# A change to a kernel

A Trainium2 kernel in Tile. Each change is traced through the code before it is run; then its result is given, and at the end why.

## The reference

~~~python
import jax, jax.numpy as jnp
from jax import lax
import numpy as np
D_MODEL = 2048
BATCH = 1
SEQ = 512
DEPTH = 1
D_RWKV = D_MODEL // 2
D_POOL = D_MODEL - D_RWKV
HEAD_SIZE = 64
N_HEADS = D_RWKV // HEAD_SIZE
DECAY_LORA = 64
ICLR_LORA = 64
VRES_LORA = 32
POOL_WINDOWS = (2, 4, 8, 16)
N_POOL_GROUPS = len(POOL_WINDOWS)
POOL_GROUP_DIM = D_POOL // N_POOL_GROUPS
D_PLE = 256
N_SHIFT = 3 * D_RWKV + DECAY_LORA + ICLR_LORA
N_IN = N_SHIFT + D_RWKV + 2 * D_POOL
RMS_EPS = 1e-6
GN_EPS = 64e-5
KK_EPS = 1e-12
kernel_name = "hybrid_rwkv7_multiscale_pool_trunk"
def rms_norm(x, g):
    xf = x.astype(jnp.float32)
    y = xf * lax.rsqrt(jnp.mean(xf * xf, axis=-1, keepdims=True) + RMS_EPS)
    return (y * g.astype(jnp.float32)).astype(x.dtype)
def token_shift(s):
    return jnp.pad(s, ((0, 0), (1, 0), (0, 0)))[:, :-1]
def wkv7_scan(r, w, k, v, kk, a):
    B, T, H, N = r.shape
    def step(S, inp):
        r_t, w_t, k_t, v_t, kk_t, a_t = inp
        sa = jnp.einsum('bhvk,bhk->bhv', S, -kk_t)
        S = (S * w_t[:, :, None, :]
             + sa[..., None] * (kk_t * a_t)[:, :, None, :]
             + v_t[..., None] * k_t[:, :, None, :])
        y_t = jnp.einsum('bhvk,bhk->bhv', S, r_t)
        return S, y_t
    xs = tuple(jnp.moveaxis(t, 1, 0) for t in (r, w, k, v, kk, a))
    S0 = jnp.zeros((B, H, N, N), jnp.float32)
    _, ys = lax.scan(step, S0, xs)
    return jnp.moveaxis(ys, 0, 1)
def head_group_norm(y, w, b):
    B, T, H, N = y.shape
    mean = jnp.mean(y, axis=-1, keepdims=True)
    var = jnp.mean(jnp.square(y - mean), axis=-1, keepdims=True)
    yn = (y - mean) * lax.rsqrt(var + GN_EPS)
    return yn.reshape(B, T, H * N) * w.astype(jnp.float32) + b.astype(jnp.float32)
def causal_multiscale_pool(u):
    B, T, _ = u.shape
    ug = u.astype(jnp.float32).reshape(B, T, N_POOL_GROUPS, POOL_GROUP_DIM)
    c = jnp.cumsum(ug, axis=1)
    pos = jnp.arange(1, T + 1, dtype=jnp.float32)
    means = []
    for g, win in enumerate(POOL_WINDOWS):
        cg = c[:, :, g]
        prev = jnp.pad(cg, ((0, 0), (win, 0), (0, 0)))[:, :T]
        cnt = jnp.minimum(pos, jnp.float32(win))
        means.append((cg - prev) / cnt[None, :, None])
    mean = jnp.stack(means, axis=2)
    return mean - ug
def setup_inputs(seed: int = 0) -> dict:
    key = jax.random.key(seed)
    ks = jax.random.split(key, 24)
    f32 = jnp.float32
    nrm = lambda k, s, sc: jax.random.normal(k, s, f32) * sc
    L = DEPTH
    return {
        "x": nrm(ks[0], (BATCH, SEQ, D_MODEL), 1.0),
        "p": nrm(ks[1], (DEPTH, BATCH, SEQ, D_PLE), 1.0),
        "norm_g": 1.0 + nrm(ks[2], (L, D_MODEL), 0.02),
        "w_in": nrm(ks[3], (L, D_MODEL, N_IN), D_MODEL ** -0.5),
        "mu": jax.random.uniform(ks[4], (L, N_SHIFT), f32),
        "w0": jax.random.uniform(ks[5], (L, D_RWKV), f32, minval=-6.0, maxval=1.0),
        "w_up": nrm(ks[6], (L, DECAY_LORA, D_RWKV), 0.1 * DECAY_LORA ** -0.5),
        "a0": nrm(ks[7], (L, D_RWKV), 0.1),
        "a_up": nrm(ks[8], (L, ICLR_LORA, D_RWKV), 0.1 * ICLR_LORA ** -0.5),
        "v0": nrm(ks[9], (L - 1, D_RWKV), 0.1),
        "v_down": nrm(ks[10], (L - 1, D_RWKV, VRES_LORA), D_RWKV ** -0.5),
        "v_up": nrm(ks[11], (L - 1, VRES_LORA, D_RWKV), 0.5 * VRES_LORA ** -0.5),
        "k_k": 0.85 + nrm(ks[12], (L, D_RWKV), 0.02),
        "k_a": 1.0 + nrm(ks[13], (L, D_RWKV), 0.02),
        "r_k": nrm(ks[14], (L, N_HEADS, HEAD_SIZE), 0.1),
        "ln_w": 1.0 + nrm(ks[15], (L, D_RWKV), 0.02),
        "ln_b": nrm(ks[16], (L, D_RWKV), 0.01),
        "w_pool": nrm(ks[17], (L, N_POOL_GROUPS, POOL_GROUP_DIM, POOL_GROUP_DIM), POOL_GROUP_DIM ** -0.5),
        "pool_scale": 0.5 + nrm(ks[18], (L, D_POOL), 0.05),
        "w_out": nrm(ks[19], (L, D_MODEL, D_MODEL), D_MODEL ** -0.5),
        "w_ple": nrm(ks[20], (L, D_PLE, D_MODEL), D_PLE ** -0.5),
        "w_pg": nrm(ks[21], (L, D_MODEL, D_MODEL), D_MODEL ** -0.5),
        "b_pg": nrm(ks[22], (L, D_MODEL), 0.01),
        "final_g": 1.0 + nrm(ks[23], (D_MODEL,), 0.02),
    }
def reference(x, p, norm_g, w_in, mu, w0, w_up, a0, a_up, v0, v_down, v_up, k_k, k_a, r_k,
              ln_w, ln_b, w_pool, pool_scale, w_out, w_ple, w_pg, b_pg, final_g):
    B, T, _ = x.shape
    dt = x.dtype
    f32 = jnp.float32
    v_first = None
    o1 = D_RWKV
    o2 = 2 * D_RWKV
    o3 = 3 * D_RWKV
    o4 = o3 + DECAY_LORA
    for i in range(DEPTH):
        h = rms_norm(x, norm_g[i])
        z = jnp.einsum('btd,dn->btn', h, w_in[i])
        zs = z[..., :N_SHIFT]
        g_rwkv = z[..., N_SHIFT:N_SHIFT + D_RWKV]
        u = z[..., N_SHIFT + D_RWKV:N_SHIFT + D_RWKV + D_POOL]
        g_pool = z[..., N_SHIFT + D_RWKV + D_POOL:]
        zs = zs + (token_shift(zs) - zs) * mu[i]
        r = zs[..., :o1]
        k = zs[..., o1:o2]
        v = zs[..., o2:o3]
        wd = zs[..., o3:o4]
        ad = zs[..., o4:]
        w_loglog = -jax.nn.softplus(-(w0[i] + jnp.tanh(wd) @ w_up[i])) - 0.5
        decay = jnp.exp(-jnp.exp(w_loglog.astype(f32)))
        a = jax.nn.sigmoid(a0[i] + ad @ a_up[i])
        if i == 0:
            v_first = v
        else:
            nu = jax.nn.sigmoid(v0[i - 1] + (v @ v_down[i - 1]) @ v_up[i - 1])
            v = v + (v_first - v) * nu
        kk = (k * k_k[i]).astype(f32).reshape(B, T, N_HEADS, HEAD_SIZE)
        kk = kk / jnp.maximum(jnp.linalg.norm(kk, axis=-1, keepdims=True), KK_EPS)
        k = k * (1.0 + (a - 1.0) * k_a[i])
        rh = r.astype(f32).reshape(B, T, N_HEADS, HEAD_SIZE)
        kh = k.astype(f32).reshape(B, T, N_HEADS, HEAD_SIZE)
        vh = v.astype(f32).reshape(B, T, N_HEADS, HEAD_SIZE)
        ah = a.astype(f32).reshape(B, T, N_HEADS, HEAD_SIZE)
        wh = decay.reshape(B, T, N_HEADS, HEAD_SIZE)
        y = wkv7_scan(rh, wh, kh, vh, kk, ah)
        y = head_group_norm(y, ln_w[i], ln_b[i])
        bonus = jnp.sum(rh * kh * r_k[i].astype(f32), axis=-1, keepdims=True) * vh
        y_rwkv = (y + bonus.reshape(B, T, D_RWKV)).astype(dt) * jax.nn.silu(g_rwkv)
        d = causal_multiscale_pool(u).astype(dt)
        y_pool = jnp.einsum('btgc,gcd->btgd', d, w_pool[i]).reshape(B, T, D_POOL)
        y_pool = y_pool * pool_scale[i] * jax.nn.silu(g_pool)
        y_mix = jnp.concatenate([y_rwkv, y_pool], axis=-1)
        x = x + jnp.einsum('btc,cd->btd', y_mix, w_out[i])
        gate = jax.nn.sigmoid(jnp.einsum('btd,de->bte', x, w_pg[i]) + b_pg[i])
        x = x + gate * jnp.einsum('btq,qd->btd', p[i], w_ple[i])
    return rms_norm(x, final_g)
_drawn_inputs = setup_inputs
def setup_inputs(seed=0):
    import zlib
    import numpy as np
    out = dict(_drawn_inputs(seed))
    spreads = {}
    factors = {'norm_g': 3.573,
     'w_up': 52.104,
     'a0': 3.607,
     'a_up': 3.809,
     'k_k': 200.0,
     'k_a': 7.509,
     'ln_w': 64.0,
     'ln_b': 200.0,
     'pool_scale': 21.985,
     'b_pg': 200.0,
     'final_g': 23.773,
     'p': 8.0,
     'w_ple': 8.0,
     'w_pg': 8.0}
    for name, (base, spread) in spreads.items():
        noise = np.random.default_rng([zlib.crc32(name.encode()), seed]).standard_normal(out[name].shape)
        drawn = base * np.exp(spread * noise) if base else spread * noise
        out[name] = __import__('jax').numpy.asarray(drawn.astype(out[name].dtype))
    for name, factor in factors.items():
        out[name] = (out[name] * factor).astype(out[name].dtype)
    return out
~~~

## The kernel

This version passes the check below. Parts that the changes do not touch are left out, as marked.

~~~python
import math
from contextlib import ExitStack
import concourse.bass as bass
import concourse.tile as tile
from concourse import mybir
from concourse.masks import make_identity
from concourse._compat import with_exitstack
F32 = mybir.dt.float32
F32R = mybir.dt.float32r
I32 = mybir.dt.int32
AF = mybir.ActivationFunctionType
ALU = mybir.AluOpType
P = 128
T = 512
D = 2048
KT = D // P
NT = T // P
DR = 1024
NJ = DR // P
LORA = 64
C = 64
NCH = T // C
DPLE = 256
WINDOWS = (2, 4, 8, 16)
O_R, O_K, O_V, O_L, O_G = 0, DR, 2 * DR, 3 * DR, 3 * DR + 128
O_U, O_GP = O_G + DR, O_G + 2 * DR
KAPPA = math.exp(-0.5)
CK = 4
@with_exitstack
def trunk_kernel(ctx: ExitStack, tc: tile.TileContext, x, p, norm_g, w_in, mu, w0, w_up, a0, a_up,
                 k_k, k_a, r_k, ln_w, ln_b, w_pool, pool_scale, w_out, w_ple, w_pg, b_pg, final_g, out):
    nc = tc.nc
    PSUM = bass.MemoryType.PSUM
    x, p, w_in, w_out, w_ple, w_pg = x[0], p[0, 0], w_in[0], w_out[0], w_ple[0], w_pg[0]
    out = out[0]
    cst = ctx.enter_context(tc.tile_pool(name="cst", bufs=1))
    dram = ctx.enter_context(tc.tile_pool(name="dram", bufs=2, space=bass.MemoryType.DRAM))
    wp = ctx.enter_context(tc.tile_pool(name="wp", bufs=4))
    hp = ctx.enter_context(tc.tile_pool(name="hp", bufs=1))
    s2 = ctx.enter_context(ExitStack())
    psA = s2.enter_context(tc.tile_pool(name="psA", bufs=2, space=PSUM))
    psM = s2.enter_context(tc.tile_pool(name="psM", bufs=3, space=PSUM))
    sx = ctx.enter_context(ExitStack())
    xp = sx.enter_context(tc.tile_pool(name="xp", bufs=4))
    psX = sx.enter_context(tc.tile_pool(name="psX", bufs=3, space=PSUM))
    xs = []
    def load_x(tt, parts):
        xt = xp.tile([P, D], F32, name=f"xt{tt}", tag="xt")
        w_ = D // parts
        for i in range(parts):
            nc.sync.dma_start(out=xt[:, i * w_:(i + 1) * w_], in_=x[tt * P:(tt + 1) * P, i * w_:(i + 1) * w_])
        xs.append(xt)
    load_x(0, 4)
    ngr = xp.tile([KT, P], F32, name="ngr", bufs=1)
    nc.sync.dma_start(out=ngr, in_=norm_g[0].rearrange("(r c) -> r c", c=P))
    load_x(1, 4)
    epsr = cst.tile([P, 1], F32, name="epsr")
    nc.gpsimd.memset(epsr, 1e-6)
    warm = cst.tile([P, 1], F32, name="warm")
    nc.scalar.activation(warm, epsr, AF.Sqrt)
    ident = cst.tile([P, P], F32, name="ident")
    make_identity(nc, ident)
    def keep_if(ap, pattern, cmp, base, mult, fill=0.0):
        nc.gpsimd.affine_select(out=ap, in_=ap, pattern=pattern, compare_op=cmp, fill=fill,
                                base=base, channel_multiplier=mult)
    blkf = xp.tile([P, P], F32, name="blkf", bufs=1)
# ... lines 67 to 69 left out
    blk = cst.tile([P, P], F32R, name="blk")
    nc.vector.tensor_copy(blk, blkf)
    seg = cst.tile([P, T], F32, name="seg")
    nc.gpsimd.memset(seg, 1.0)
    nc.gpsimd.memset(seg.rearrange("p (c t) -> p c t", t=C)[:, :, 0:1], 0.0)
    msk = cst.tile([P, 3, C], F32, name="msk")
# ... lines 76 to 80 left out
    i32 = cst.tile([P, 8, 32], F32, name="i32")
# ... lines 82 to 89 left out
    for n_, _, r_ in names:
        col[n_] = nr
        nr += r_
    prow = xp.tile([nr, P], F32, name="prow", bufs=1)
    prm = cst.tile([P, nr], F32, name="prm")
    ngc = cst.tile([P, KT], F32, name="ngc")
    dprm = cst.tile([P, 25 + 9 * 8], F32, name="dprm")
    def pc(n_, i):
        return prm[:, col[n_] + i:col[n_] + i + 1]
    def dp(o, i):
        return dprm[:, o + i:o + i + 1]
    hhi = hp.tile([P, KT, T], F32R, name="hhi", tag="ahi")
    hlo = hp.tile([P, KT, T], F32R, name="hlo", tag="alo")
    def wsplit(src, kt, n, nm):
        raw = wp.tile([P, kt, n], F32, name=f"raw_{nm}", tag="raw")
        nc.sync.dma_start(out=raw, in_=src)
        hi = wp.tile([P, kt, n], F32R, name=f"whi_{nm}", tag="whi")
        lo = wp.tile([P, kt, n], F32R, name=f"wlo_{nm}", tag="wlo")
        nc.scalar.copy(hi, raw)
        nc.vector.tensor_tensor(lo, raw, hi.bitcast(F32), ALU.subtract)
        return hi, lo
    def split(hi, lo, src):
        c_ = nc.scalar.copy(hi, src)
        nc.vector.tensor_tensor(lo, src, hi.bitcast(F32), ALU.subtract)
        return c_
    def rsqrt(y, v, t):
        nc.vector.tensor_scalar(y.bitcast(I32), v.bitcast(I32), -0.5, float(0x5F3759DF), ALU.mult, ALU.add)
        nc.vector.tensor_scalar(v, v, -0.5, None, ALU.mult)
        for _ in range(3):
            if v.shape[-1] * v.shape[1] == 1:
                nc.vector.scalar_tensor_tensor(t, y, v, y, ALU.mult, ALU.mult)
            else:
                nc.vector.tensor_tensor(t, y, v, ALU.mult)
                nc.vector.tensor_tensor(t, t, y, ALU.mult)
            nc.vector.scalar_tensor_tensor(y, t, 1.5, y, ALU.add, ALU.mult)
    pin = [False]
    def mm(*a, **k):
        i = nc.tensor.matmul(*a, **k)
        return tc.keep_in_program_order(i) if pin[0] else i
    def tr(*a):
        i = nc.tensor.transpose(*a)
        return tc.keep_in_program_order(i) if pin[0] else i
    def mm3(ps, wh, wl, xh, xl, first, last):
        mm(ps, wh, xh, start=first, stop=False)
        mm(ps, wh, xl, start=False, stop=False)
        return mm(ps, wl, xh, start=False, stop=last)
    plan, ready = [], {}
    def plan_cols(c0, nm):
        for c in range(KT // CK):
            plan.append((nm, c, w_in[c * CK * P:(c + 1) * CK * P, c0:c0 + P].rearrange("(k p) n -> p k n", p=P), CK, P))
    def chunk(nm, c, ahead=2):
        while (nm, c) not in ready or ahead > 0:
            if (nm, c) in ready:
                ahead -= 1
            if not plan:
                break
            n_, c_, src, kt, w_ = plan.pop(0)
            if (n_, c_) not in ready:
                ready[n_, c_] = wsplit(src, kt, w_, f"{n_}_{c_}")
        return ready.pop((nm, c))
    yd = dram.tile([KT, P, T], F32, name="yd", bufs=1)
    LORD = (2, "l", "l", "l", "l", 3)
# ... lines 152 to 154 left out
    EC = 512
# ... lines 156 to 164 left out
    pled = dram.tile([T, D], F32, name="pled", bufs=1)
# ... lines 166 to 185 left out
    def load_l():
        n_, c_, src, kt, w_ = plan.pop(0)
        raw = wp.tile([P, kt, w_], F32, name=f"raw_{n_}_{c_}", tag="raw")
        nc.sync.dma_start(out=raw, in_=src)
        lraw.append(raw)
# ... lines 191 to 195 left out
    for n_, src, r_ in names:
        flat = src[0].rearrange("h n -> (h n)") if n_ == "r_k" else src[0]
        nc.sync.dma_start(out=prow[col[n_]:col[n_] + r_, :], in_=flat.rearrange("(r c) -> r c", c=P))
    WPOS, SPOS = (5, 7, 9, 11), (5, 10)
    def stats(tt, parts=2):
        w_ = D // parts
        ss = xp.tile([P, parts], F32, name=f"ss{tt}", tag="ss")
        for i in range(parts):
            cs = slice(i * w_, (i + 1) * w_)
            junk = xp.tile([P, w_], F32, name=f"junk{tt}_{i}", tag=f"junk{i % 2}", bufs=2)
# ... lines 206 to 210 left out
        rs = xp.tile([P, 1], F32, name=f"rs{tt}", tag="rs")
# ... lines 212 to 221 left out
    pt = psM.tile([P, T], F32, name="pt_prm", tag="m")
# ... lines 223 to 225 left out
    zl = psA.tile([P, T], F32, name="zl", tag="acc")
    def half(hf):
        return slice(256 * hf, 256 * hf + 256)
    def xt_half(hf, d):
        hc = half(hf)
        pt = (psM, psX)[d % 2].tile([P, T], F32, name=f"pt_h{hf}_{d}", tag="mx"[d % 2])
        for i in range(2):
            src = xs[2 * hf + i][:, d * P:(d + 1) * P]
            nc.tensor.transpose(pt[:, i * P:(i + 1) * P], src, ident)
        nc.scalar.activation(hhi[:, d, hc], pt[:, 0:256], AF.Copy, scale=ngc[:, d:d + 1])
        nc.vector.scalar_tensor_tensor(hlo[:, d, hc], pt[:, 0:256], ngc[:, d:d + 1], hhi[:, d, hc].bitcast(F32),
                                       ALU.mult, ALU.subtract)
    def z_half(hf, d):
        hc = half(hf)
        wh, wl = wl_[d // CK]
        mm3(zl[:, hc], wh[:, d % CK, :], wl[:, d % CK, :], hhi[:, d, hc], hlo[:, d, hc], d == 0, d == KT - 1)
    wl_ = []
    for d in range(KT):
        xt_half(0, d)
        if d in WPOS:
            c = len(wl_)
            wh = wp.tile([P, CK, P], F32R, name=f"whi_l_{c}", tag="whi")
            wl = wp.tile([P, CK, P], F32R, name=f"wlo_l_{c}", tag="wlo")
# ... lines 249 to 257 left out
    pt = psM.tile([P, T], F32, name="pt_prm", tag="m")
# ... lines 259 to 262 left out
    for g, win in enumerate(WINDOWS):
        t_ = cst.tile([P, win], F32, name=f"rc{g}")
# ... lines 265 to 267 left out
    def derived(o, n_, cnt, m_, a_):
        nc.vector.tensor_scalar(dprm[:, o:o + cnt], prm[:, col[n_]:col[n_] + cnt], m_, a_, ALU.mult, ALU.add)
# ... lines 270 to 280 left out
    pp = spp.enter_context(tc.tile_pool(name="pp", bufs=2))
    s2a = ctx.enter_context(ExitStack())
    rw = s2a.enter_context(tc.tile_pool(name="rw", bufs=1))
    psS = s2a.enter_context(tc.tile_pool(name="psS", bufs=1, space=PSUM))
    psY = s2a.enter_context(tc.tile_pool(name="psY", bufs=2, space=PSUM))
    pin[0] = True
    wab = {}
    def load_ab(j):
        jc = slice(j * P, (j + 1) * P)
        w2 = []
        for nm, src in (("u", w_up), ("a", a_up)):
            raw = rw.tile([P, P], F32, name=f"{nm}r{j}", tag=f"l{nm}r")
            for h in range(2):
                nc.scalar.dma_start(out=raw[64 * h:64 * h + 64, :], in_=src[0, :, jc])
            w2.append((raw, rw.tile([P, P], F32R, name=f"{nm}s{j}", tag=f"l{nm}s")))
        wab[j] = w2
    load_ab(0)
    sbd = [rw.tile([P, P], F32, name=f"sbd{i}") for i in range(2)]
    zsp = [rw.tile([P, P], F32, name=f"zs{i}") for i in range(2)]
    uaz = [rw.tile([P, P], F32R, name=f"uaz{i}") for i in range(2)]
# ... lines 301 to 304 left out
    def shifted(ps, dst, mi):
        nc.scalar.activation(dst, ps, AF.Copy, scale=dp(0, mi))
        nc.vector.scalar_tensor_tensor(dst[:, 1:T], ps[:, 0:T - 1], pc("mu", mi), dst[:, 1:T], ALU.mult, ALU.add)
    def silu2(ps, dst):
        nc.scalar.activation(dst, ps, AF.Tanh, scale=0.5)
        nc.vector.scalar_tensor_tensor(dst, dst, 1.0, ps, ALU.add, ALU.mult)
    la = rw.tile([P, T], F32, name="la", tag="t", bufs=4)
    shifted(zl, la, 24)
    nc.scalar.activation(la[0:64, :], la[0:64, :], AF.Tanh)
    lal = rw.tile([P, T], F32R, name="lal")
    hh = []
    for nm, rows in (("u", slice(0, 64)), ("a", slice(64, 128))):
        dup = rw.tile([P, T], F32, name=f"dup_{nm}", tag="t", bufs=4)
        for h in range(2):
            nc.scalar.dma_start(out=dup[64 * h:64 * h + 64, :], in_=la[rows, :])
        t_ = rw.tile([P, T], F32R, name=f"{nm}hh")
# ... lines 321 to 326 left out
    def zcols(ps, nm):
        for c in range(KT // CK):
            wh, wl = chunk(nm, c)
            for k in range(CK):
                kk = c * CK + k
                mm3(ps, wh[:, k, :], wl[:, k, :], hhi[:, kk, :], hlo[:, kk, :], kk == 0, kk == KT - 1)
                place[0] = 3 * (kk + 1)
                yield 3
    def pool_unit(n):
        g, i = n // 4, n % 2
        win = WINDOWS[g]
        ps = psA.tile([P, T], F32, name=f"zb{n}", tag="acc")
        yield from zcols(ps, f"b{n}")
        if n % 4 < 2:
            u_ = pp.tile([P, T], F32, name=f"u{n}", tag="u")
# ... lines 342 to 344 left out
            while w_ < win:
                n_ = pp.tile([P, T], F32, name=f"sw{n}_{w_}", tag="sw")
# ... lines 347 to 351 left out
            if i == 0:
                dhl[g] = (pp.tile([P, 2, T], F32R, name=f"dh{g}", tag="dh", bufs=1),
                          pp.tile([P, 2, T], F32R, name=f"dl{g}", tag="dl", bufs=1))
# ... lines 355 to 358 left out
        sgp = pp.tile([P, T], F32, name=f"sgp{n}", tag="sgp", bufs=1)
        silu2(ps, sgp)
        pq = psM.tile([P, T], F32, name=f"pp{n}", tag="m")
# ... lines 362 to 369 left out
    def embed_unit(ec):
        ws = [chunk(f"e{ec}_{k}", 0) for k in range(2)]
        for tt in range(NT):
            ts_ = slice(tt * P, (tt + 1) * P)
            pq = (psA, psM)[tt % 2].tile([P, EC], F32, name=f"pple{ec}_{tt}", tag=("acc", "m")[tt % 2])
# ... lines 375 to 382 left out
            t_ = pp.tile([P, EC], F32, name=f"ple{ec}_{tt}", tag=("u", "sw")[tt % 2])
# ... lines 384 to 386 left out
    def stream():
        for kind, nm, j in jobs:
# ... lines 389 to 394 left out
            if kind == "p":
                for k in range(2):
                    pt = psM.tile([P, T], F32, name=f"ppt{k}", tag="m")
                    for tt in range(NT):
                        tr(pt[:, tt * P:(tt + 1) * P], pn[0][:, tt, k * P:(k + 1) * P], ident)
                    a_ = rw.tile([P, T], F32R, name=f"phi{k}", tag=("sk", "sr")[k], bufs=2)
                    b_ = rw.tile([P, T], F32R, name=f"plo{k}", tag=("sv", "sg")[k], bufs=2)
# ... lines 402 to 405 left out
            ps = psA.tile([P, T], F32, name=f"z{nm}{j}", tag="acc")
            yield from zcols(ps, f"{nm}{j}")
            t_ = rw.tile([P, T], F32, name=f"s{nm}{j}", tag=f"s{nm}", bufs=2)
# ... lines 409 to 415 left out
    def pump(n):
        debt[0] += n
        while debt[0] > 0:
            c = next(big, None)
            if c is None:
                debt[0] = 0
                return
            debt[0] -= c
    def pump_to(n):
        debt[0] += n
        unit, half = sum(HC), HC[2]
        off = (place[0] + debt[0]) % unit
        debt[0] += min((-off, half - off, unit - off), key=abs)
        pump(0)
    def need(nm, j):
        while (nm, j) not in zt:
            if next(big, None) is None:
                assert (nm, j) in zt
        return zt[nm, j]
    pws, kks, late = {}, {}, [None]
    H1, H2, H3, H4, H5, HE = 6, 12, 20, 8, 13, 40
    def decay_and_rate(j):
        (ur, us), (ar_, as_) = wab.pop(j)
        for raw, st, z_, lo, hi in ((ur, us, uaz[0], slice(64, 128), slice(0, 64)),
                                    (ar_, as_, uaz[1], slice(0, 64), slice(64, 128))):
            nc.scalar.copy(st, raw)
            nc.scalar.copy(z_[hi, :], raw[hi, :])
            nc.vector.tensor_tensor(st[lo, :], raw[lo, :], st[lo, :].bitcast(F32), ALU.subtract)
        ps = psM.tile([P, T], F32, name=f"pu{j}", tag="m")
        mm(ps, us, uhh, start=True, stop=False)
        mm(ps, uaz[0], lal, start=False, stop=True)
        sig = rw.tile([P, T], F32, name=f"sig{j}", tag="t", bufs=4)
        nc.scalar.activation(sig, ps, AF.Tanh, scale=0.5, bias=dp(81, j))
        nc.vector.tensor_scalar(sig, sig, 0.5, 0.5, ALU.mult, ALU.add)
        nc.vector.tensor_tensor_scan(sig, seg, sig, 0.0, ALU.mult, ALU.add)
        pw = rw.tile([P, NCH, C + 1], F32, name=f"pw{j}", tag="pw", bufs=2)
        ipw = rw.tile([P, NCH, C], F32, name=f"ipw{j}", tag="ipw")
        nc.gpsimd.memset(pw[:, :, 0:1], 1.0)
        sig3 = sig.rearrange("p (c t) -> p c t", t=C)
        nc.scalar.activation(pw[:, :, 1:C + 1], sig3, AF.Exp, scale=-KAPPA)
        nc.scalar.activation(ipw, sig3, AF.Exp, scale=KAPPA)
        ps = psM.tile([P, T], F32, name=f"pa{j}", tag="m")
        mm(ps, as_, ahh, start=True, stop=False)
        mm(ps, uaz[1], lal, start=False, stop=True)
        tha = rw.tile([P, T], F32, name=f"tha{j}", tag="tha")
        nc.scalar.activation(tha, ps, AF.Tanh, scale=0.5, bias=dp(25, j))
        pws[j] = (pw, ipw, tha)
    st_ = {}
    def prepare_key(j):
        k_ = need("k", j)
        kk = rw.tile([P, T], F32, name=f"kk{j}", tag="kk")
        nc.scalar.activation(kk, k_, AF.Square, scale=pc("k_k", j))
        kqh = rw.tile([P, T], F32R, name=f"kqh{j}", tag="t", bufs=4)
        kql = rw.tile([P, T], F32R, name=f"kql{j}", tag="t", bufs=4)
        split(kqh, kql, kk)
        kks[j] = (kk, kqh, kql)
    def norm_key(j):
        kk, kqh, kql = kks[j]
        ps = psM.tile([P, T], F32, name=f"pss{j}", tag="m")
        mm(ps, blk, kqh, start=True, stop=False)
        mm(ps, blk, kql, start=False, stop=True)
        late[0] = nc.vector.tensor_scalar(kk, ps, 1e-24, None, ALU.max)
    def scale_key(j):
        k_, kk = need("k", j), kks[j][0]
        nc.vector.reciprocal(kk, kk)
        nc.vector.scalar_tensor_tensor(kk, k_, pc("k_k", j), kk, ALU.mult, ALU.mult)
        kks[j] = kk
    def prepare(j):
        k_, r_, v_ = need("k", j), need("r", j), need("v", j)
        pw, ipw, tha = pws.pop(j)
        kk = kks.pop(j)
        if j + 1 < NJ:
            load_ab(j + 1)
        ar = rw.tile([P, NCH // 2, 4, C], F32, name=f"ar{j}", tag="ar", bufs=2)
        bk = rw.tile([P, NCH // 2, 4, C], F32, name=f"bk{j}", tag="bk")
        k4 = kk.rearrange("p (q c t) -> p q c t", c=2, t=C)
        pw4 = pw.rearrange("p (q c) t -> p q c t", c=2)
        i4 = ipw.rearrange("p (q c) t -> p q c t", c=2)
        kp = rw.tile([P, T], F32, name=f"kp{j}", tag="kp")
        nc.vector.tensor_scalar(kp, tha, dp(33, j), dp(41, j), ALU.mult, ALU.add)
        nc.vector.tensor_tensor(kp, kp, k_, ALU.mult)
        nc.vector.tensor_scalar(tha, tha, 0.5, 0.5, ALU.mult, ALU.add)
        nc.vector.tensor_tensor(ar[:, :, 0::3, :], r_.rearrange("p (q c t) -> p q c t", c=2, t=C),
                                pw4[:, :, :, 1:C + 1], ALU.mult)
        nc.vector.tensor_tensor(bk[:, :, 0::3, :], kp.rearrange("p (q c t) -> p q c t", c=2, t=C), i4, ALU.mult)
        nc.vector.scalar_tensor_tensor(ar[:, :, 1:3, :], k_.rearrange("p (q c t) -> p q c t", c=2, t=C), dp(89, j),
                                       pw4[:, :, :, 0:C], ALU.mult, ALU.mult)
        nc.vector.tensor_tensor(kk, kk, tha, ALU.mult)
        nc.vector.tensor_tensor(bk[:, :, 1:3, :], k4, i4, ALU.mult)
        nc.vector.scalar_tensor_tensor(kp, r_, dp(49, j), kp, ALU.mult, ALU.mult)
        kph = rw.tile([P, T], F32R, name=f"kph{j}", tag="t", bufs=4)
        kpl = rw.tile([P, T], F32R, name=f"kpl{j}", tag="t", bufs=4)
        split(kph, kpl, kp)
        bkd = dram.tile([P, NCH * P], F32, name=f"bkd{j}", tag="bkd")
        nc.sync.dma_start(out=bkd, in_=bk.rearrange("p q s c -> p (q s c)"))
        st_[j] = dict(pw=pw, ar=ar, bk=bk, bkd=bkd, v_=v_, kp=(kph, kpl))
    bkn = rw.tile([P, NCH, P], F32, name="bkn")
    def turn_key(j, hf):
        cs = slice(4 * hf, 4 * hf + 4)
        nc.vector.transpose(bkn[:, cs, :].rearrange("p c (b k) -> p (c b) k", k=32),
                            st_[j]["bg"][:, cs, :, :].rearrange("p c b k -> p (c b) k"))
    def scores(j):
        ar, bk, v_ = (st_[j][n_] for n_ in ("ar", "bk", "v_"))
        kph, kpl = st_[j].pop("kp")
        mt = rw.tile([P, 2, 8, 2, C], F32, name=f"mt{j}", tag="mt", bufs=2)
        pm = [[psM.tile([P, T], F32, name=f"pm{j}_{par}0", tag="m"),
               psY.tile([P, T], F32, name=f"pm{j}_{par}1", tag="y")] for par in range(2)]
        for par in range(2):
            for q in range(4):
                for h in range(2):
                    rows = slice(64 * h, 64 * h + 64)
                    mm(pm[par][h][:, q * P:(q + 1) * P], bk[rows, q, 2 * par:2 * par + 2, :],
                       ar[rows, q, 2 * par:2 * par + 2, :], start=True, stop=True)
        for par in range(2):
# ... lines 530 to 533 left out
        ps = psM.tile([P, T], F32, name=f"pbo{j}", tag="m")
        mm(ps, blk, kph, start=True, stop=False)
        mm(ps, blk, kpl, start=False, stop=True)
        bv = rw.tile([P, T], F32, name=f"bv{j}", tag="bv", bufs=2)
        nc.vector.tensor_tensor(bv, ps, v_, ALU.mult)
        nd = dram.tile([2, 2, 8, 32, 32], F32, name=f"nd{j}", tag="nd")
        for par in range(2):
# ... lines 541 to 546 left out
        for i in range(2):
            t_ = rw.tile([P, 16, 32], F32, name=f"n32{j}_{i}", tag=("kk", "kp")[i])
            n_ = nc.sync.dma_start(out=t_, in_=nd[:, :, :, 16 * i:16 * i + 16, :].rearrange(
                "a b u r c -> (a b u) r c").unsqueeze(0).to_broadcast([4, 32, 16, 32]))
            nb.append(t_)
        bg = rw.tile([P, NCH, 4, 32], F32, name=f"bg{j}", tag="bk")
        with tc.issue_after(n_.ins):
            for q in range(4):
                nc.sync.dma_start(out=bg[32 * q:32 * q + 32],
                                  in_=st_[j]["bkd"].rearrange("(b k) (c q i) -> q k c b i", b=4, q=4, i=32)[q])
        st_[j].update(mt=mt, nb=nb, bv=bv, bg=bg)
    def invert(j):
        nb = st_[j].pop("nb")
        xw = rw.tile([P, 8, 32], F32, name=f"xw{j}", tag="xw")
        tm = rw.tile([P, 8, 32], F32, name=f"tm{j}", tag="tm")
        for s in range(31):
            n_, w_ = s // 4 + 1, 31 - s
            xin = i32 if s == 0 else xw
            nc.vector.tensor_tensor(tm[:, 0:n_, 0:w_], xin[:, 0:n_, s:s + 1].to_broadcast([P, n_, w_]),
                                    nb[s // 16][:, s % 16:s % 16 + 1, s + 1:32].to_broadcast([P, n_, w_]), ALU.mult)
            if s == 0:
                nc.gpsimd.tensor_copy(xw, i32)
            nc.vector.tensor_tensor(xw[:, 0:n_, s + 1:32], xw[:, 0:n_, s + 1:32], tm[:, 0:n_, 0:w_], ALU.add)
            yield
        xd = dram.tile([2, 2, 8, 8, 4, 32], F32, name=f"xd{j}", tag="xd")
        for q in range(4):
            nc.sync.dma_start(out=xd[:, :, :, :, q, :].rearrange("a b u i c -> (a b u) i c"),
                              in_=xw[32 * q:32 * q + 32])
        x1 = rw.tile([P, 8, C], F32, name=f"x1{j}", tag="x1", bufs=2)
        nc.gpsimd.memset(x1, 0.0)
        for par in range(2):
            pb = 64 * (1 - par)
            for b in range(2):
                nc.sync.dma_start(out=x1[pb + 32 * b:pb + 32 * b + 32, :, 32 * b:32 * b + 32],
                                  in_=xd[par, b].rearrange("u i q c -> (i q) u c"))
        st_[j]["x1"] = x1
    def gather(j):
        d = st_[j]
        v_, mt = d.pop("v_"), d["mt"]
        if j + 1 < NJ:
            prepare_key(j + 1)
            decay_and_rate(j + 1)
        uv = rw.tile([P, NCH, P], F32, name=f"uv{j}", tag="uv")
        ps = psY.tile([P, T], F32, name=f"pv{j}", tag="y")
        for tt in range(NT):
            tr(ps[:, tt * P:(tt + 1) * P], v_[:, tt * P:(tt + 1) * P], ident)
        pv = ps.rearrange("p (t c) -> p t c", c=P)
        nc.scalar.copy(uv[0:64, 0::2, :], pv[0:64])
        nc.scalar.copy(uv[64:128, 1::2, :], pv[64:128])
        if j == 0:
            turn_key(0, 0)
            turn_key(0, 1)
        pump(H4)
        d.update(uv=uv)
        if j + 1 < NJ:
            norm_key(j + 1)
        pump(H5)
        pump(HX)
        x1 = d["x1"]
        def units(fn):
            for u in range(8):
                for par in range(2):
                    fn(u, par, 64 * (1 - par))
        y1 = rw.tile([P, 8, 32], F32, name=f"y1{j}", tag="tm")
        with tc.issue_after(late[0].ins):
            yt = [nc.vector.transpose(y1[pb:pb + 32], x1[pb:pb + 32, :, 0:32]) for pb in (0, 64)]
        if j + 1 < NJ:
            with tc.issue_after(yt[0].ins), tc.issue_after(yt[1].ins):
                scale_key(j + 1)
        ps3 = psM.tile([P, 8, 32], F32, name=f"pq2{j}", tag="m")
        units(lambda u, par, pb: mm(ps3[pb + 32:pb + 64, u, :],
                                                  mt[pb:pb + 32, par, u, 1 - par, 32:64],
                                                  y1[pb:pb + 32, u, :], start=True, stop=True,
                                                  tile_position=(pb, pb + 32)))
        q2t = rw.tile([P, 8, 32], F32, name=f"q2{j}", tag="xw")
        with tc.high_priority(offset=HP):
            for pb in (0, 64):
                nc.scalar.copy(q2t[pb + 32:pb + 64], ps3[pb + 32:pb + 64])
        psv = psM.tile([P, 8, C], F32, name=f"pmv{j}", tag="m")
        units(lambda u, par, pb: mm(psv[pb:pb + 64, u, :], mt[64 - pb:128 - pb, par, u, 1 - par, :],
                                    uv[64 - pb:128 - pb, 2 * (u // 2) + par, 64 * (u % 2):64 * (u % 2) + 64],
                                    start=True, stop=True))
        ps4 = psM.tile([P, 8, 32], F32, name=f"px2{j}", tag="m")
        units(lambda u, par, pb: mm(ps4[pb:pb + 32, u, :], q2t[pb + 32:pb + 64, u, :],
                                                  x1[pb + 32:pb + 64, u, 32:64], start=True, stop=True,
                                                  tile_position=(pb + 32, pb)))
        for pb in (0, 64):
            nc.scalar.copy(x1[pb:pb + 32, :, 32:64], ps4[pb:pb + 32])
        mv = rw.tile([P, 4, P], F32, name=f"mv{j}", tag="mv")
        nc.scalar.copy(zsp[0][64:128, :].rearrange("p (h t) -> p h t", h=2), psv[64:128, 0:2, :])
        nc.scalar.copy(mv.rearrange("p q (h t) -> p (q h) t", h=2), psv)
        d["mv"] = mv
        pump(H1)
        if pending:
            pending.pop()()
        pump(H1)
    def recur(j, work, between):
        d = st_.pop(j)
        pw, ar, mt, bv, uv, mv, x1 = (d[n_] for n_ in ("pw", "ar", "mt", "bv", "uv", "mv", "x1"))
        hop = [0]
        HC1, HC2, HC3 = HC
        lead = [None]
        def step():
            hop[0] += 1
            if hop[0] > HS:
                with tc.issue_after(lead[0].ins):
                    for _ in range(HN):
                        next(work, None)
        ysb = rw.tile([P, NT, P], F32, name=f"ysb{j}", tag="t", bufs=4)
        pys = {}
        for ch in range(NCH):
# ... lines 658 to 662 left out
            if ch % 4 == 0:
                pys[ch // 4] = psY.tile([P, T], F32, name=f"py{j}_{ch}", tag="y")
            py = pys[ch // 4]
            zs = zsp[par]
            if ch > 0:
                mm(py[:, sl], ar[:, q, 2 * par:2 * par + 2, :], cur, start=ch in (1, 4), stop=True,
                                 skip_group_check=True)
                with tc.high_priority(offset=HP):
                    lead[0] = nc.vector.tensor_tensor(zs[pb:pb + 64], py[pb:pb + 64, sl], mv[pb:pb + 64, q, :],
                                                      ALU.add)
                step()
                pump(HC1)
            if ch == NCH - 1 and j + 1 < NJ:
                with tc.issue_after(lead[0].ins):
                    turn_key(j + 1, 0)
                    turn_key(j + 1, 1)
            psu = psS.tile([P, T], F32, name=f"pu{j}_{ch}", tag="s")
            mm(psu[:, 0:P], x1[:, 2 * q:2 * q + 2, :], zs, start=True, stop=True)
            for h in range(2):
                hc = slice(64 * h, 64 * h + 64)
                with tc.high_priority(offset=HP):
                    nc.scalar.copy(uv[pb:pb + 64, ch, hc], psu[hc, hc])
            step()
            pump(HC2)
            if ch < NCH - 1:
                pss = psS.tile([P, T], F32, name=f"ps{j}_{ch}", tag="s")
                mm(pss[:, 0:P], bkn[:, ch, :], uv[:, ch, :], start=True, stop=True)
                for h in range(2):
                    hc = slice(64 * h, 64 * h + 64)
                    with tc.high_priority(offset=HP):
                        if ch == 0:
                            lead[0] = nc.vector.tensor_scalar(nxt[hc, hc], pss[hc, hc], pcc[hc], None, ALU.mult)
                        else:
                            lead[0] = nc.vector.scalar_tensor_tensor(nxt[hc, hc], pss[hc, hc], pcc[hc], s0p[hc, :],
                                                                     ALU.mult, ALU.add)
                s0p = rw.tile([P, C], F32, name=f"s0p{j}_{ch}", tag="s0p", bufs=2)
                pcn = pw[:, ch + 1, C:C + 1]
# ... lines 700 to 725 left out
        st = rw.tile([P, 8, 6], F32, name=f"st{j}", tag="st")
        mvr = rw.tile([P, 8, 2], F32, name=f"mvr{j}", tag="mvr")
        y8 = ysb.rearrange("p q (h c) -> p (q h) c", h=2)
        for i in range(8):
            nc.vector.bn_stats(st[:, i, :], y8[:, i, :])
        for i in range(8):
            nc.vector.bn_aggr(mvr[:, i, :], st[:, i, :])
        rs8 = rw.tile([P, 8, 1], F32, name=f"rs8{j}", tag="rs8")
        ve8 = rw.tile([P, 8, 1], F32, name=f"ve8{j}", tag="ve8")
        nc.vector.tensor_scalar(ve8, mvr[:, :, 1:2], 64e-5, None, ALU.add)
        nt8 = rw.tile([P, 8, 1], F32, name=f"nt8{j}", tag="nt8")
        rsqrt(rs8, ve8, nt8)
        for i in range(8):
            nc.vector.tensor_scalar(y8[:, i, :], y8[:, i, :], mvr[:, i, 0:1], rs8[:, i, :],
                                    ALU.subtract, ALU.mult)
        def finish():
            sg = need("g", j)
            ps = psM.tile([P, T], F32, name=f"pyt{j}", tag="m")
            for tt in range(NT):
                tr(ps[:, tt * P:(tt + 1) * P], ysb[:, tt, :], ident)
            yo = rw.tile([P, T], F32, name=f"yo{j}", tag="t", bufs=4)
            nc.scalar.activation(yo, ps, AF.Identity, scale=dp(57, j), bias=dp(65, j))
            nc.vector.tensor_tensor(yo, yo, bv, ALU.add)
            nc.vector.tensor_tensor(yo, yo, sg, ALU.mult)
            nc.scalar.dma_start(out=yd[j], in_=yo)
        pending.append(finish)
    HC, HT, HX = (6, 9, 9), 130, 13
    HS, HN = 5, 2
    HP = 1000
    pending = []
# ... lines 756 to 769 left out
    for j in range(NJ):
        def between():
            pump(H3 if j + 1 < NJ else HC[2])
            if j + 1 < NJ:
                scores(j + 1)
                pump_to(H2)
        if j + 1 == NJ:
            pn.append(rw.tile([P, NT, DPLE], F32, name="pn", tag="ar", bufs=2))
            for h in range(2):
                nc.scalar.dma_start(out=pn[0][:, 2 * h:2 * h + 2, :],
                                    in_=p[256 * h:256 * h + 256, :].rearrange("(t p) q -> p t q", p=P))
        if j + 1 < NJ:
            prepare(j + 1)
        recur(j, invert(j + 1) if j + 1 < NJ else iter(()), between)
        if j + 1 < NJ:
            gather(j + 1)
    pump(HE)
    pending.pop()()
    s2a.close()
    psB = ctx.enter_context(tc.tile_pool(name="psB", bufs=3, space=PSUM))
    lp = ctx.enter_context(tc.tile_pool(name="lp", bufs=1))
    sy = ctx.enter_context(ExitStack())
    ymp = sy.enter_context(tc.tile_pool(name="ymp", bufs=1))
    yhi = ymp.tile([P, KT, T], F32R, name="yhi")
    ylo = ymp.tile([P, KT, T], F32R, name="ylo")
    AHEAD = 6
    def load_y(k):
        t_ = ymp.tile([P, T], F32, name=f"yin{k}", tag="yin", bufs=AHEAD)
        nc.scalar.dma_start(out=t_, in_=yd[k])
        split(yhi[:, k, :], ylo[:, k, :], t_)
    for k in order[:AHEAD]:
# ... lines 801 to 803 left out
    x2hi = hp.tile([P, KT, T], F32R, name="x2hi", tag="ahi")
    x2lo = hp.tile([P, KT, T], F32R, name="x2lo", tag="alo")
    x2d = dram.tile([T, D], F32, name="x2d", bufs=1)
    KEEP, LATE = 8, 4
    TP = 40
    nacc = [0]
    def acc_tile(nm):
        nacc[0] += 1
        pool, tag = (psB, "accb") if nacc[0] % 5 in (1, 2, 3) else (psA, "acc")
        return pool.tile([P, EC], F32, name=nm, tag=tag)
    def proj(w, hi_, lo_, ec, nm, ks=range(KT), tts=range(NT), keep=None, aside=None):
        acc = {tt: acc_tile(f"acc_{nm}{ec}_{tt}") for tt in tts}
        for i, k in enumerate(ks):
# ... lines 817 to 819 left out
            if (f"{nm}{ec}_{k}", 0) in ready:
                wh, wl = ready.pop((f"{nm}{ec}_{k}", 0))
            elif nm == "o" and ec == 0 and i < 4:
                wh, wl = chunk(f"{nm}{ec}_{k}", 0)
            elif keep is None or LATE <= i < KT - KEEP:
                wh, wl = wsplit(src, 1, EC, f"{nm}{ec}_{k}")
            else:
                raw = wp.tile([P, 1, EC], F32, name=f"raw_{nm}{ec}_{k}", tag="raw")
                nc.sync.dma_start(out=raw, in_=src)
                if i < 2:
                    if i == 0:
                        two = [pp.tile([P, 2, EC], F32R, name=f"{g}k", tag=g, bufs=1) for g in ("dh", "dl")]
                    wh, wl = (g[:, i:i + 1, :] for g in two)
                else:
                    own = i < KT - 4
                    wh, wl = ((kp_ if own else wp).tile([P, 1, EC], F32R, name=f"{g}k{k}",
# ... lines 836 to 844 left out
            if aside is not None and i == 2:
                with tc.issue_after(e_.ins):
                    hi = aside()
                with tc.issue_after(hi.ins):
                    recall(0, lp)
        return acc
    ples = {}
    def recall(ec, pool):
        ples[ec] = []
        for tt in range(NT):
            t_ = pool.tile([P, EC], F32, name=f"pler{ec}_{tt}", tag="ple", bufs=4)
            nc.scalar.dma_start(out=t_, in_=pled[tt * P:(tt + 1) * P, ec * EC:(ec + 1) * EC])
            ples[ec].append(t_)
    for ec in range(D // EC):
        es = slice(ec * EC, (ec + 1) * EC)
        acc = proj(w_out, yhi, ylo, ec, "o", order)
        x2 = []
        for tt in range(NT):
            rows = slice(tt * P, (tt + 1) * P)
            t_ = pp.tile([P, EC], F32, name=f"x2_{ec}_{tt}", tag=("u", "sw")[tt // 2])
            nc.scalar.dma_start(out=t_, in_=x[rows, es])
            nc.vector.tensor_tensor(t_, acc[tt], t_, ALU.add)
            nc.scalar.dma_start(out=x2d[rows, es], in_=t_)
            x2.append(t_)
        def turn(ec=ec, x2=x2):
            for i in range(EC // P):
                pt = psM.tile([P, T], F32, name=f"px2_{ec}_{i}", tag="m")
                for tt in range(NT):
                    nc.tensor.transpose(pt[:, tt * P:(tt + 1) * P], x2[tt][:, i * P:(i + 1) * P], ident)
                hi = split(x2hi[:, 4 * ec + i, :], x2lo[:, 4 * ec + i, :], pt)
            return hi
# ... lines 876 to 878 left out
    with tc.tile_pool(name="fp", bufs=2) as fp, tc.tile_pool(name="kp_", bufs=1) as kp_:
        x3 = [fp.tile([P, D], F32, name=f"x3_{tt}", bufs=1) for tt in range(NT)]
        ssq = [fp.tile([P, D // EC + 1], F32, name=f"ssq{tt}", bufs=1) for tt in range(NT)]
        LAST = D // EC - 1
        WIDE, ENDS = 256, 6
        kept = {}
        def vectors(ec):
            es = slice(ec * EC, (ec + 1) * EC)
            bB = fp.tile([P, EC], F32, name=f"bB{ec}", tag="bB")
            nc.scalar.dma_start(out=bB, in_=b_pg[0:1, es].to_broadcast([P, EC]))
            gB = fp.tile([P, EC], F32, name=f"gB{ec}", tag="gB")
            nc.scalar.dma_start(out=gB, in_=final_g[es].unsqueeze(0).to_broadcast([P, EC]))
            return bB, gB
        sq = [None]
        def behind(i, of):
            tc.add_manual_dep(i.ins, of.ins.name, mybir.DependencyInfo(mybir.DependencyClass.NoSync,
                                                                       mybir.DependencyReason.DATA))
        def gate(acc, ec, tt, cs, part, begun=None):
# ... lines 897 to 903 left out
            else:
                all_ = (lp if ec == LAST else fp).tile([P, EC], F32, name=f"gt{ec}_{tt}", **(
# ... lines 906 to 924 left out
        def mean(tt, parts):
            rs = fp.tile([P, 1], F32, name=f"frs{tt}", tag="frs")
            nc.vector.tensor_reduce(rs, ssq[tt][:, 0:parts], mybir.AxisListType.X, ALU.add)
            nc.vector.tensor_scalar(rs, rs, 1.0 / D, 1e-6, ALU.mult, ALU.add)
            return rs
        def root(tt, rs):
            if tt < NT - 1:
                sq[0] = nc.scalar.activation(rs, rs, AF.Sqrt)
            else:
                nc.scalar.activation(rs, ssq[tt][:, LAST + 1:LAST + 2], AF.Sqrt, bias=rs, scale=1.0 / D)
            if tt < NT - 1:
                with tc.issue_after(sq[0].ins):
                    nc.scalar.activation(warm, epsr, AF.Tanh)
            nc.vector.reciprocal(rs, rs)
            return rs
# ... lines 940 to 955 left out
        def fetch(ec, tt):
            x2_ = fp.tile([P, EC], F32, name=f"x2r{ec}_{tt}", tag="x2r", bufs=4)
            nc.scalar.dma_start(out=x2_, in_=x2d[tt * P:(tt + 1) * P, ec * EC:(ec + 1) * EC])
            pre[tt] = (x2_, ple[tt])
# ... lines 960 to 977 left out
        for tt in range(NT):
            ts_ = slice(tt * P, (tt + 1) * P)
            def products(a_, ks, hc, first=False, last=True):
                for k in ks:
                    wh, wl = kept[k]
                    mm3(a_, x2hi[:, k, ts_], x2lo[:, k, ts_], wh[:, 0, hc], wl[:, 0, hc], first and k == ks[0],
                        last and k == ks[-1])
# ... lines 985 to 1008 left out
_INS = ["x", "p", "norm_g", "w_in", "mu", "w0", "w_up", "a0", "a_up", "k_k", "k_a", "r_k", "ln_w", "ln_b",
        "w_pool", "pool_scale", "w_out", "w_ple", "w_pg", "b_pg", "final_g"]
def kernel(**inputs):
# ... lines 1012 to 1016 left out
    for name in _INS:
        a = _np.ascontiguousarray(inputs[name])
        arrays[f"in_{name}_dram"] = a
        args.append(nc.dram_tensor(f"in_{name}_dram", a.shape, mybir.dt.from_np(a.dtype), kind="ExternalInput").ap())
    args.append(nc.dram_tensor("out_dram", (1, T, D), F32, kind="ExternalOutput").ap())
# ... lines 1022 to 1026 left out
~~~

## The check

Each version is built for the chip and then run in the instruction-level simulator with its race detector on. The run must end, and the outputs must be finite and agree with the reference within bounds. A version can fail by a data race, a semaphore race, a deadlock, NaN or inf, wrong values, a read of memory that it has not written, or a refusal by the build. The simulator fills memory that was never written with NaN and refuses most reads of bytes that still belong to an earlier tile. Tile gives a tile its slot at its first write; tiles of one tag take their slots in the order in which the code first writes them, while other ready work may be reordered; a deadlock over slots is found when the kernel is built. The race detector takes semaphore waits and drains, with what follows from them, as order. Queue order serves between TensorE's matmuls and transposes, except in the row-tile case below; on another engine it does not order a compute instruction's write after an earlier compute instruction's read, whatever the distance. It also counts as data races, when nothing orders them, two engines on one PSUM bank and 32-partition quadrant, reads included; two matmuls from different row tiles of one tiling mode into one bank and quadrant; and two Pool instructions in which different Q7 cores both read or both write the same 16 partitions, the cores being counted from each operand's start partition. A wait on an engine's compute instruction covers its earlier compute instructions. Most reads of SBUF or PSUM bytes last written under another tensor's name are refused, padding included.

## Change 1, to the kernel above

~~~diff
--- before.py
+++ after.py
@@ -501,8 +501,11 @@
         nc.vector.scalar_tensor_tensor(ar[:, :, 1:3, :], k_.rearrange("p (q c t) -> p q c t", c=2, t=C), dp(89, j),
                                        pw4[:, :, :, 0:C], ALU.mult, ALU.mult)
         nc.vector.tensor_tensor(kk, kk, tha, ALU.mult)
-        nc.vector.tensor_tensor(bk[:, :, 1:3, :], k4, i4, ALU.mult)
-        nc.vector.scalar_tensor_tensor(kp, r_, dp(49, j), kp, ALU.mult, ALU.mult)
+        made = nc.vector.tensor_tensor(bk[:, :, 1:3, :], k4, i4, ALU.mult)
+        with tc.issue_after(made.ins):
+            nc.vector.scalar_tensor_tensor(kp, r_, dp(49, j), kp, ALU.mult, ALU.mult)
+            if gates:
+                gates.pop()()
         kph = rw.tile([P, T], F32R, name=f"kph{j}", tag="t", bufs=4)
         kpl = rw.tile([P, T], F32R, name=f"kpl{j}", tag="t", bufs=4)
         split(kph, kpl, kp)
@@ -610,8 +613,10 @@
         y1 = rw.tile([P, 8, 32], F32, name=f"y1{j}", tag="tm")
         with tc.issue_after(late[0].ins):
             yt = [nc.vector.transpose(y1[pb:pb + 32], x1[pb:pb + 32, :, 0:32]) for pb in (0, 64)]
+        with tc.issue_after(yt[0].ins), tc.issue_after(yt[1].ins):
+            end = normed.pop()() if normed else yt[1]
         if j + 1 < NJ:
-            with tc.issue_after(yt[0].ins), tc.issue_after(yt[1].ins):
+            with tc.issue_after(yt[0].ins), tc.issue_after(end.ins):
                 scale_key(j + 1)
         ps3 = psM.tile([P, 8, 32], F32, name=f"pq2{j}", tag="m")
         units(lambda u, par, pb: mm(ps3[pb + 32:pb + 64, u, :],
@@ -638,7 +643,7 @@
         d["mv"] = mv
         pump(H1)
         if pending:
-            pending.pop()()
+            gates.append(pending.pop()())
         pump(H1)
     def recur(j, work, between):
         d = st_.pop(j)
@@ -735,9 +740,15 @@
         nc.vector.tensor_scalar(ve8, mvr[:, :, 1:2], 64e-5, None, ALU.add)
         nt8 = rw.tile([P, 8, 1], F32, name=f"nt8{j}", tag="nt8")
         rsqrt(rs8, ve8, nt8)
-        for i in range(8):
-            nc.vector.tensor_scalar(y8[:, i, :], y8[:, i, :], mvr[:, i, 0:1], rs8[:, i, :],
-                                    ALU.subtract, ALU.mult)
+        def scale():
+            for i in range(8):
+                last = nc.vector.tensor_scalar(y8[:, i, :], y8[:, i, :], mvr[:, i, 0:1], rs8[:, i, :],
+                                               ALU.subtract, ALU.mult)
+            return last
+        if j + 1 < NJ:
+            normed.append(scale)
+        else:
+            scale()
         def finish():
             sg = need("g", j)
             ps = psM.tile([P, T], F32, name=f"pyt{j}", tag="m")
@@ -745,14 +756,16 @@
                 tr(ps[:, tt * P:(tt + 1) * P], ysb[:, tt, :], ident)
             yo = rw.tile([P, T], F32, name=f"yo{j}", tag="t", bufs=4)
             nc.scalar.activation(yo, ps, AF.Identity, scale=dp(57, j), bias=dp(65, j))
-            nc.vector.tensor_tensor(yo, yo, bv, ALU.add)
-            nc.vector.tensor_tensor(yo, yo, sg, ALU.mult)
-            nc.scalar.dma_start(out=yd[j], in_=yo)
+            def gate_out():
+                nc.vector.tensor_tensor(yo, yo, bv, ALU.add)
+                nc.vector.tensor_tensor(yo, yo, sg, ALU.mult)
+                nc.scalar.dma_start(out=yd[j], in_=yo)
+            return gate_out
         pending.append(finish)
     HC, HT, HX = (6, 9, 9), 130, 13
     HS, HN = 5, 2
     HP = 1000
-    pending = []
+    pending, normed, gates = [], [], []
     need("k", 0)
     need("r", 0)
     prepare_key(0)
@@ -780,11 +793,13 @@
                                     in_=p[256 * h:256 * h + 256, :].rearrange("(t p) q -> p t q", p=P))
         if j + 1 < NJ:
             prepare(j + 1)
+        elif gates:
+            gates.pop()()
         recur(j, invert(j + 1) if j + 1 < NJ else iter(()), between)
         if j + 1 < NJ:
             gather(j + 1)
     pump(HE)
-    pending.pop()()
+    pending.pop()()()
     s2a.close()
     psB = ctx.enter_context(tc.tile_pool(name="psB", bufs=3, space=PSUM))
     lp = ctx.enter_context(tc.tile_pool(name="lp", bufs=1))
~~~

### Trace

1. The diff, hunk by hunk.
 - `prepare`: the second `bk` write is named `made`. The last `kp` product and a popped gate sit in `issue_after(made.ins)`. Touches `kp`, `yo`, `bv`, `sg` and `yd`.
 - `gather`, middle: `normed.pop()()` runs after `yt`, giving `end`; `scale_key(j + 1)` follows `yt[0]` and `end`. Touches `ysb`, `mvr`, `rs8`.
 - `gather`, end: `finish` is called and its result goes on `gates`.
 - `recur`, statistics: the eight normalising ops become `scale`, deferred except for the last j.
 - `finish`: the two products and the store become `gate_out`.
 - The lists `normed` and `gates` are created beside `pending`.
 - Main loop: `elif gates: gates.pop()()`; the tail call becomes `pending.pop()()()`.
 No shape, index, PSUM bank or pool size changes.

2. Is every closure run exactly once, in the right order?
 - Trip j=0: `prepare(1)` finds `gates` empty. `recur(0)` appends scale 0 and finish 0. `gather(1)` pops scale 0, then finish 0, and pushes gate 0.
 - Trip j=1: `prepare(2)` pops gate 0, `recur(1)` appends scale 1 and finish 1, and `gather(2)` pops both.
 - Trip j=6: `prepare(7)` pops gate 5; `gather(7)` runs scale 6 and finish 6 and pushes gate 6.
 - Trip j=7: `elif gates` pops gate 6. `recur(7)` has j+1=8, so `scale()` runs at once. The tail runs finish 7 and then gate 7.
 A first `gather(0)` before the loop would find both lists empty and set `end = yt[1]`, an instruction with `.ins`. The lists are made before `need("k", 0)`, ahead of any call into these functions that is printed. Eight scales, eight finishes, eight gates.

3. Do the closures hold the right tiles? `scale` captures `y8`, `mvr`, `rs8` as locals of one `recur` call. `gate_out` captures `yo`, `sg`, and that call's `bv` and `j`. Each `recur` call has its own frame, so gate 0, run while j=1, still writes `yd[0]`. `last` is bound by a loop of eight trips, so `end.ins` exists.

4. Does `finish` read normalised data? In `gather(j+1)`, the line `end = normed.pop()() if normed else yt[1]` is traced well before `gates.append(pending.pop()())`. The transposes of `ysb[:, tt, :]` therefore see the scale writes as earlier accesses and Tile adds the wait. For j=7 scale precedes finish too. In the gate, both in-place products on `yo` come after the activation that writes it, and the DMA after them.

5. Single-buffer statistics: `mvr` and `rs8` default to one buffer, with tags from the variable name. `mvr(j)` is now read in `gather(j+1)`; `mvr(j+1)` is first written at the end of `recur(j+1)`, which is later code. `st`, `ve8` and `nt8` finish inside `recur` as before. No write of a successor is traced ahead of the moved reads.

6. Tag `"t"` has four slots. Does the longer life of `yo` fill them in a cycle? First writes around a middle trip j=1:
 - kph2, kpl2 in `prepare(2)`;
 - ysb1 in `recur(1)`;
 - kqh3, kql3, sig3 in `gather(2)`;
 - yo1 in finish 1;
 - kph3, kpl3 in `prepare(3)`.
 kph2 and kpl2 are released by the `pbo` matmuls of `scores(2)`, called from `between`. When sig3 is written the holders can be ysb1, kqh3, kql3, sig3: four. yo1 needs one back; kqh3 and kql3 end at `norm_key(3)`, traced earlier, and sig3 ends at its two Exp reads. Neither waits on yo1.
 Then kph3 and kpl3 come with yo1 and possibly ysb1 still held: four again. ysb2 can use ysb1's slot, freed by the finish transposes. Gate 1 frees yo1 and is traced before kph3's first write, so no holder depends on a later claimant.

7. `bv` has two slots. bv1 is written in `scores(1)` in trip 0, bv2 in trip 1, bv3 in `scores(3)` in trip 2. The last read of bv1 is gate 1, in `prepare(3)` at the start of trip 2, ahead of `recur(2)` and its `between`. The margin is narrow but in the right order. For j=6, bv6 and bv7 are the last two tiles.

8. `sg` has two slots as well. sg(j) is now held until gate j. sg(j+2) must wait for it. Between finish j and gate j, the stream advances by `pump(H1)` and by `need` of k, r, v for j+2. Could sg(j+2) be traced there? The job order and part of `stream` are left out. Even then a hold-up becomes a cycle only if gate j depends on something behind sg(j+2). Gate j needs yo(j), bv(j), sg(j), all earlier, and `made`, which rests on the key, rate and `bk` of j+2. A cycle would need key or rate work of j+2 in the pinned TensorE order after a stalled g(j+2). `prepare_key(j+2)` has already called `need("k", j+2)`, and `decay_and_rate(j+2)` was traced, both before finish j. `made`'s inputs are thus earlier than that window. The operands r and v of j+2 matter to neither product `made` nor its kk chain; r enters the preceding `ar` write, on which `made` carries no printed edge. Nothing in the window can stand in front of gate j through `made`.
 At the end, `plo1` takes tag `"sg"`. It needs `pn[0]`, appended in trip 7 with no pump between that and gate 6. So gate 6 is traced before it.

9. Do the new order edges form a loop? `scale` follows `yt`; `yt` follows `late[0]` and x1(j+1). `scale_key(j+2)` follows `end`. scale reads only results of `recur(j)`, traced before. `made` follows `scale_key(j+2)` through kk, and gate j follows `made`. The TensorE pins place finish's transposes after the `ps3`, `psv` and `ps4` products, which need yt but not the gate. All edges run forward in the trace. `bk(j+2)` itself waits for `bg(j+1)`, read by `turn_key(j+1)` in `recur(j)`, or at `gather(0)` for j+1=0: earlier too.

10. Neighbours and engines. The `issue_after` edge falls only on instructions of the VectorE, so the `nc.scalar` store inside the gate gains none; it still waits on the second product by data. The second product and store read and write the same tiles as before, full 128 partitions in SBUF, so the two inputs of each product start in the same quadrant, which the Trainium skill's Vector engine page asks for. The added edges are NoSync, but data waits remain generated from tile accesses.

11. Store and reload: `yd[7]` is written by the tail before `s2a.close()`, and `yd[6]` in trip 7. The `load_y` reads come after the close, so `yo` dies before `rw` is freed and every `yd` row has its writer traced first.

12. Weighing. No data, slot or PSUM fault follows from the printed lines. The riskiest new access is gate j's late read of `sg(j)` and `yo(j)`. It is closed by `if gates: gates.pop()()`, standing ahead of kph's first write, and by `made` resting on work traced before finish. The hidden job order leaves a small residue of deadlock. A pass is forecast.

Verdict before the run: it passes the check (chance of passing: 87 in 100).

### Result

The version passed the check. It also gave the right result on a Trainium2 chip.

## Why change 1 passed

A near version produced NaN or inf:

~~~text
NonfiniteError: yd_136 has 65536 nan elements, 100%
~~~

From that version to this one:

~~~diff
--- before.py
+++ after.py
@@ -794,4 +794,6 @@
         if j + 1 < NJ:
             prepare(j + 1)
+        elif gates:
+            gates.pop()()
         recur(j, invert(j + 1) if j + 1 < NJ else iter(()), between)
         if j + 1 < NJ:
~~~

Rule, from the code: a deferred closure does its work only if some line calls it. Gates 0 to 5 are popped inside `prepare`, in trips 1 to 6. Gate 6 is pushed by `gather(7)` in trip 6. Trip 7 has j+1 = `NJ`, so `prepare` is skipped, and the tail `pending.pop()()()` calls gate 7 straight from its finish, never touching `gates`. Only `elif gates: gates.pop()()` runs gate 6, which holds the two products and `nc.scalar.dma_start(out=yd[j], in_=yo)`.

The near version lacks just those two lines, so gate 6 stays in the list and `yd[6]` has no writer. Never-written memory is filled with NaN. The message counts 65536 elements, 100%, which is P × T = 128 × 512: one row of `yd`, whose tile has KT = 16 such rows. The message does not name the read; it is likely `load_y(6)`, through `nc.scalar.dma_start(out=t_, in_=yd[k])`.

On a chip such a row would hold leftover DRAM bytes (not run). The complete version passed both simulator and chip.

The trace in hindsight. Step 2 decided it: it walked trips 0, 1, 6 and 7 and found gate 6 popped by the `elif`, eight gates in all; the near run confirms that line is needed. Step 5 is wrong that the tags of `mvr` and `rs8` come from the variable name: the code gives `tag="mvr"` and `tag="rs8"` outright; the single buffer is right. Step 8's "`made`'s inputs are thus earlier than that window", echoed in step 12, is too broad: the ops that rewrite `tha` and `kk` for `made` are traced in `prepare`, after the `need` calls, and only their own inputs come before finish j. Its conclusion about `made` does not change. Step 9 has one loose phrase: "the `ps3`, `psv` and `ps4` products, which need yt". By data `psv` reads only `mt` and `uv`; it is merely pinned in program order behind `ps3`, which does read `y1`. The forward ordering stands. Step 8 rested on the hidden job order and `stream`; the pass settles its deadlock doubt for this build. Step 11's "every `yd` row has its writer" relies for rows 8 to 15 on left-out lines, likely those of `pool_unit`. Step 12 named the `sg`/`yo` lifetime as riskiest, though the `elif` was the line that had to be there.

To carry over. When a loop's work is deferred into a list and popped in the next trip, check that the last deferred item is still called in the trip where the usual popping call is skipped, before its output is read.
